# A change to a kernel

A Trainium2 kernel in raw Bass. Each change is traced through the code before it is run; then its result is given, and at the end why.

## The inputs

From the reference program:

~~~python
D_MODEL = 1024
BATCH = 1
SEQ = 128
DEPTH = 2
DEC_BATCH = 1
DEC_SEQ = 512
PAST_LEN = 128
GRID_W = 64
EPS = 1e-6
ROPE_BASE = 10000.0
Q_BLOCK = 128
N_BRANCH = 4
BRANCH_W = D_MODEL // 4
NA_HEADS = 4
NA_HEAD_DIM = 64
NA_KH = 8
NA_KW = 16
MLA_HEADS = 4
MLA_NOPE = 64
MLA_ROPE = 32
MLA_V = 64
MLA_Q_RANK = 384
MLA_KV_RANK = 256
DF_HEADS = 4
DF_HD = 32
DF_V = 64
SSM_HEADS = 4
SSM_P = 64
SSM_GROUPS = 2
SSM_N = 64
SSM_CONV = 3
SSM_CHUNK = 128
SSM_CONV_DIM = SSM_HEADS * SSM_P + 2 * SSM_GROUPS * SSM_N
N_EXPERTS = 16
EXPERT_FF = 1024
CAP_FACTOR = 2
IN_WIDTHS = (NA_HEADS * NA_HEAD_DIM, NA_HEADS * NA_HEAD_DIM, NA_HEADS * NA_HEAD_DIM,
             MLA_Q_RANK, MLA_KV_RANK, MLA_ROPE,
             DF_HEADS * 2 * DF_HD, DF_HEADS * 2 * DF_HD, DF_HEADS * DF_V,
             SSM_HEADS * SSM_P, SSM_HEADS * SSM_P, SSM_GROUPS * SSM_N, SSM_GROUPS * SSM_N, 2 * SSM_HEADS,
             N_BRANCH * D_MODEL)
IN_WIDTH = sum(IN_WIDTHS)
~~~

The reference program's inputs, by name, type and shape:

~~~text
x_prompt: float32 [1, 128, 1024]
x_sample: float32 [1, 512, 1024]
cache_na_k: float32 [1, 2, 128, 4, 64]
cache_na_v: float32 [1, 2, 128, 4, 64]
cache_mla_ckv: float32 [1, 2, 128, 256]
cache_mla_krope: float32 [1, 2, 128, 32]
cache_df_k: float32 [1, 2, 128, 4, 2, 32]
cache_df_v: float32 [1, 2, 128, 4, 64]
state_ssm: float32 [1, 2, 2, 4, 64, 64]
c: float32 [1, 1024]
c_ctx: float32 [1024]
mod_w: float32 [2, 1024, 6144]
mod_b: float32 [2, 6144]
norm1_g: float32 [2, 1024]
norm2_g: float32 [2, 1024]
w_in: float32 [2, 1024, 7080]
na_rel_bias: float32 [2, 4, 15, 31]
mla_q_norm_g: float32 [2, 384]
mla_kv_norm_g: float32 [2, 256]
mla_w_uq: float32 [2, 384, 384]
mla_w_ukv: float32 [2, 256, 512]
df_lambda: float32 [2, 4, 32]
df_subln_g: float32 [2, 64]
ssm_conv_w: float32 [2, 3, 512]
ssm_conv_b: float32 [2, 512]
ssm_dt_bias: float32 [2, 2, 4]
ssm_a_log: float32 [2, 2, 4]
ssm_d: float32 [2, 4]
ssm_norm_g: float32 [2, 256]
w_branch: float32 [2, 4, 256, 1024]
w_out: float32 [2, 1024, 1024]
router_w: float32 [2, 1024, 16]
exp_w_gate: float32 [2, 16, 1024, 1024]
exp_w_up: float32 [2, 16, 1024, 1024]
exp_w_down: float32 [2, 16, 1024, 1024]
final_norm_g: float32 [1024]
~~~

## The kernel

This version passes the check below. Parts that the changes do not touch are left out, as marked.

~~~python
import math
from contextlib import ExitStack, contextmanager
import numpy as np
import concourse.bass as bass
from concourse import mybir
F32 = mybir.dt.float32
F32R = mybir.dt.float32r
ALU = mybir.AluOpType
ACT = mybir.ActivationFunctionType
AXX = mybir.AxisListType.X
P = 128
D = 1024
KD = D // P
SAMPLE, PROMPT, CTX = 512, 128, 128
T = SAMPLE + PROMPT
NT = T // P
KEYS = SAMPLE + CTX + PROMPT
OWN_P = SAMPLE + CTX
DEPTH = 2
GRID_W = 64
ROWS = SAMPLE // GRID_W
EPS = 1e-6
HEADS = 4
# ... lines 24 to 26 left out
SLOTS = CAP_S + CAP_P
# ... lines 28 to 35 left out
class Count:
    def __init__(self, sem):
        self.sem, self.n = sem, 0
    def mark(self, ins):
        self.n += 1
        ins.then_inc(self.sem, 1)
        return self.n
    def link(self, eng, ins):
        self.mark(ins)
        eng.wait_ge(self.sem, self.n)
class Load:
    def __init__(self, sem):
        self.sem, self.n = sem, 0
# ... lines 49 to 58 left out
        def sem(name):
            s = own.enter_context(nc.semaphore(name + tag))
            sems.append(s.num)
            return s
# ... lines 63 to 75 left out
C_ID, C_LE, C_GE, C_ROT, C_BLK, C_ONE, C_SLOT, C_WIN = 0, 128, 256, 384, 512, 640, 768, 768 + SLOTS + 1
# ... lines 77 to 79 left out
V_MODB, V_N1, V_N2, V_QG, V_KVG, V_SUB, V_CW, V_CB, V_DTB, V_ALOG, V_SD, V_SG, V_LAM = (
# ... lines 81 to 97 left out
        g["ps"] = whole.enter_context(nc.psum_tensor("ps", [P, 8, 512], F32))
        g["cst"] = sb("cst", [P, C_END])
        g["x"] = sb("x", [P, KD, T])
        g["h"] = sb("h", [P, KD, T])
        g["vec"] = sb("vec", [P, V_END])
# ... lines 103 to 124 left out
                tensor(heads, "sz", [P, 2, T])
# ... lines 126 to 162 left out
IN_RAW, EXPERT_RAW = [P, 2, KD, 2 * P + 4], [P, 4, KD, 512]
# ... lines 164 to 178 left out
class Spread:
# ... lines 180 to 194 left out
        act.activation(self.tile[:, 0:1], self.g["cst"][:, C_ONE:C_ONE + 1], table)
# ... lines 196 to 200 left out
        v.tensor_scalar(self.tile[:], self.g["ps"][:, 6, 0:QW], 32.0 * 32.0 / D, 32.0 * 32.0 * EPS, ALU.mult, ALU.add).then_inc(self.ms_ready, 1)
    def reciprocal(self, v):
        v.wait_ge(self.root_ready, 1)
        v.reciprocal(self.tile[:], self.tile[:]).then_inc(self.rstd_ready, 1)
def spread_rows(pe, g, tile):
    for q in range(4):
        last = pe.matmul(spread_place(g)[:, q], g["cst"][32 * q:32 * q + 32, C_ONE:C_ONE + P], tile[32 * q:32 * q + 32], start=True, stop=True)
# ... lines 208 to 212 left out
def begin(nc, io, g):
    cond, silu, vec, x, h = g["cond"], g["silu"], g["vec"], g["x"], g["h"]
    with stage(nc, "") as (block, sem, sb):
        th = sb("cond_tanh", [P, KD, 2])
# ... lines 217 to 222 left out
        tanh_done, chain = sem("cond_tanh_done"), Count(sem("begin_vector_chain"))
# ... lines 224 to 237 left out
        def _(act):
            act.wait_ge(cond_loaded, 16)
            act.activation(th[:], cond[:], ACT.Tanh, scale=0.5).then_inc(tanh_done, 1)
            act.wait_ge(x_loaded, 16)
            for k in range(0, KD, 2):
                act.activation(h[:, k], x[:, k], ACT.Square).then_inc(sq_ready, 1)
            norm1.sqrt(act)
        @block.tensor
        def _(pe):
# ... lines 247 to 251 left out
            pe.wait_ge(chain.sem, 3)
# ... lines 253 to 272 left out
class Modulation:
    def __init__(self, io, g, layer, name, sem, sb, first, n, width, slots, bank, banks, held=0):
        self.io, self.g, self.layer, self.first, self.n, self.width = io, g, layer, first, n, width
        self.bank, self.banks, self.blocks = bank, banks, width // P
# ... lines 277 to 280 left out
        self.sums_done, self.rows_done, self.cols_done, self.added = (
            sem(name + "_mod_" + k) for k in ("sums_done", "rows_done", "cols_done", "added"))
# ... lines 283 to 320 left out
    def add_bias(self, v):
        a, z = self.first, self.first + self.blocks * self.n
        v.wait_ge(self.cols_done, self.n)
        v.tensor_tensor(self.g["mod"][:, a:z, :], self.columns_place().rearrange("p (a b) -> p a b", b=2),
                        self.g["vec"][:, V_MODB + a:V_MODB + z].unsqueeze(2).broadcast_to([P, z - a, 2]), ALU.add).then_inc(self.added, 1)
        v.wait_ge(self.added, 1)
    def gain(self, v, out, first, norm_gain):
        v.scalar_tensor_tensor(out=out, in0=self.g["mod"][:, first:first + KD, :], scalar=1.0,
                               in1=self.g["vec"][:, norm_gain:norm_gain + KD].unsqueeze(2).broadcast_to([P, KD, 2]),
                               op0=ALU.add, op1=ALU.mult).then_inc(self.added, 1)
MOD_AHEAD, MOD_CHUNKS = 16, 48
MOD_A = MOD_AHEAD // 4
PART_W, EVERY, FIRST = 512, 3, 5
QW = T // 4
def projections(nc, io, g, layer):
    ps, h, x, gain, shift = g["ps"], g["h"], g["x"], g["gs1"], g["mod"][:, 0:KD, :]
    kt, qt, v_sb, sx, sz = g["kt"], g["qt"], g["v"], g["sx"], g["sz"]
    cst = g["cst"]
    raw, raw_loaded = g["in_raw"], g["in_raw_loaded"]
    RAW, SPLIT, WV = 2, 2, IN_RAW[3]
    NU = FEATURE_UNITS + 2
    HALF = T // 2
# ... lines 343 to 356 left out
    with stage(nc, g["tag"]) as (block, sem, sb):
# ... lines 358 to 445 left out
        def _(v):
            def split_lo(i):
                v.wait_ge(w_hi_ready, i + 1)
                n = width(i)
                v.tensor_tensor(wlo[:, i % SPLIT, :, 0:n], raw[:, i % RAW, :, 0:n],
                                whi[:, i % SPLIT, :, 0:n].bitcast(F32), ALU.subtract).then_inc(w_lo_ready, 1)
            def normalise(k):
                v.tensor_tensor(quarters(h[:, k]), quarters(x[:, k]), spread_place(g), ALU.mult).then_inc(xn_ready, 1)
            def tokens_lo(k):
                v.wait_ge(h_hi_ready, k + 1)
                v.tensor_tensor(h_lo[:, k], h[:, k], h_hi[:, k].bitcast(F32), ALU.subtract).then_inc(h_lo_ready, 1)
            normalise(0)
            normalise(1)
            def first_lo(half, w_lo_done):
                v.wait_ge(first_hi_ready, half + 1)
                a = slice(half * (KD // 2), (half + 1) * (KD // 2))
                v.tensor_tensor(wlo[:, 0, a, 0:width(0)], raw[:, 0, a, 0:width(0)], whi[:, 0, a, 0:width(0)].bitcast(F32),
                                ALU.subtract).then_inc(w_lo_done, 1)
# ... lines 464 to 473 left out
        def _(act):
            def split_hi(i):
                act.wait_ge(raw_loaded[i % RAW], layer * (16 * NU // RAW) + 16 * (i // RAW + 1))
                if i >= SPLIT:
                    act.wait_ge(chunk_done, 2 * (i - SPLIT + 1))
                n = width(i)
                act.activation(whi[:, i % SPLIT, :, 0:n], raw[:, i % RAW, :, 0:n], ACT.Copy).then_inc(w_hi_ready, 1)
            def first_hi(half):
                act.wait_ge(raw_loaded[0], layer * (16 * NU // RAW) + 16)
                a = slice(half * (KD // 2), (half + 1) * (KD // 2))
                act.activation(whi[:, 0, a, 0:width(0)], raw[:, 0, a, 0:width(0)], ACT.Copy).then_inc(first_hi_ready, 1)
            first_hi(0)
            act.sem_inc(w_hi_ready, 1)
            for k in range(KD):
# ... lines 488 to 490 left out
                act.activation(h[:, k, 0:SAMPLE], h[:, k, 0:SAMPLE], ACT.Identity,
                               bias=shift[:, k, 0:1], scale=gain[:, k, 0:1]).then_inc(h_ready, 1)
                act.wait_ge(h_ready, k + 1)
                act.wait_ge(h_prompt_ready, k + 1)
                act.activation(h_hi[:, k], h[:, k], ACT.Copy).then_inc(h_hi_ready, 1)
# ... lines 496 to 506 left out
def latent_heads(nc, io, g, layer):
    ps, cst, vec, kt, qt, cq = g["ps"], g["cst"], g["vec"], g["kt"], g["qt"], g["cq"]
    qn, qr, kn, mv = g["qn"], g["qr"], g["kn"], g["mv"]
    SPLIT = ((0, SAMPLE, 0), (SAMPLE, T, OWN_P))
    def pair(b, n=T):
        return ps[:, b:b + 2].rearrange("p a b -> p (a b)")[:, 0:n]
    with stage(nc, g["tag"]) as (block, sem, sb):
# ... lines 514 to 547 left out
        def _(sp):
            up.start(sp, wuq[:], layer_row(io["w_uq"], layer).rearrange("(k p) n -> p k n", p=P))
            up.start(sp, wukv[:], layer_row(io["w_ukv"], layer).rearrange("(k p) n -> p k n", p=P))
            sp.dma_start(g["bias"][:], layer_row(io["bias"], layer)).then_inc(bias_loaded, 16)
# ... lines 552 to 556 left out
        def _(act):
# ... lines 558 to 564 left out
            for n in range(2):
                act.wait_ge(ms_ready, n + 1)
                act.activation(root[:, n], ms[:, n], ACT.Sqrt).then_inc(root_ready, 1)
            for i in range(NU):
                act.wait_ge(up_done, i + 1)
                for dst, a, z in units[i][0]:
                    act.activation(dst, pair(2 * ((i + 2) % 3), z), ACT.Copy).then_inc(up_copied, 1)
# ... lines 572 to 613 left out
        def _(v):
# ... lines 615 to 624 left out
            for n, width in ((0, QR), (1, KVR)):
                v.wait_ge(sums_done, n + 1)
                v.tensor_scalar(ms[:, n], ps[:, 4 + n, 0:QW], 32.0 * 32.0 / width, 32.0 * 32.0 * EPS, ALU.mult, ALU.add).then_inc(ms_ready, 1)
            for n in range(2):
                v.wait_ge(root_ready, n + 1)
                v.reciprocal(rstd[:, n], root[:, n]).then_inc(rstd_ready, 1)
# ... lines 631 to 644 left out
class Gates:
    KH = KD // 2
    HALF = T // 2
    def __init__(self, io, g, layer, name, sem, sb, first, bank, th):
        self.io, self.layer, self.first, self.th = io, layer, first, th
# ... lines 650 to 663 left out
    def store(self, sp, c):
        sp.wait_ge(self.tanh_done, 2 * c + 2)
        sp.dma_start(self.io["gate_rows"][self.first + c], self.th[:, c % 3]).then_inc(self.stored[c % 3], 16)
# ... lines 667 to 669 left out
    def split_hi(self, act, m):
        act.wait_ge(self.raw_loaded[m % 2], 16 * (m // 2 + 1))
        if m >= 3:
            c, kh = divmod(m - 3, 2)
            if kh == 0:
                act.wait_ge(self.first_used, c + 1)
            else:
                act.wait_ge(self.half_done, 2 * c + 2)
        act.activation(self.whi[:, m % 3], self.raw[:, m % 2], ACT.Copy).then_inc(self.w_hi_ready, 1)
    def split_lo(self, v, m):
        v.wait_ge(self.w_hi_ready, m + 1)
        v.tensor_tensor(self.wlo[:, m % 3], self.raw[:, m % 2], self.whi[:, m % 3].bitcast(F32), ALU.subtract).then_inc(self.w_lo_ready, 1)
    def half(self, pe, j):
# ... lines 683 to 698 left out
    def tanh(self, act, j):
# ... lines 700 to 703 left out
        act.activation(self.th[:, c % 3, o * self.HALF:(o + 1) * self.HALF], self.out, ACT.Tanh, scale=0.5).then_inc(self.tanh_done, 1)
ATTENTION_GATES = 20
def attention(nc, io, g, layer):
    ps, cst, vec, kt, qt, br = g["ps"], g["cst"], g["vec"], g["kt"], g["qt"], g["br"]
    qn, qr, kn, mv, vv, bias = g["qn"], g["qr"], g["kn"], g["mv"], g["v"], g["bias"]
# ... lines 709 to 722 left out
        units.append(dict(branch=branch, hd=hd, t=t, comp=comp, parts=parts, vals=vals, pair=pair,
                          scale=(64 ** -0.5, 96 ** -0.5, 32 ** -0.5)[branch],
                          biased=branch == NA and t < NT - 1,
                          last=branch != DF or comp == 1,
                          keys=(0, OWN_P) if t < NT - 1 else (OWN_P, KEYS)))
    for branch in (NA, MLA):
# ... lines 729 to 757 left out
    with stage(nc, g["tag"]) as (block, sem, sb):
# ... lines 759 to 777 left out
        chain = Count(sem("attention_vector_chain"))
# ... lines 779 to 841 left out
        def _(act):
# ... lines 843 to 856 left out
            def copy_turned(u):
# ... lines 858 to 862 left out
                act.activation(pt[:, o % 4, 0:n], ps[:, 4:6].rearrange("p a b -> p (a b)")[:, 0:n],
                               ACT.Copy).then_inc(turned_copied, 1)
# ... lines 865 to 878 left out
        def _(v):
# ... lines 880 to 925 left out
                v.tensor_copy(br[rows, x["branch"], x["hd"] // 2, x["t"] * P:(x["t"] + 1) * P],
                              ps[rows, out_bank, 0:P]).then_inc(pair_out_copied, 1)
            gates.split_lo(v, 0)
            gates.split_lo(v, 1)
            for i in range(NPAIR + 2):
# ... lines 931 to 940 left out
                if i + 2 < NG:
                    gates.split_lo(v, i + 2)
def ssm(nc, io, g, layer):
    ps, cst, vec, sx, sz, br = g["ps"], g["cst"], g["vec"], g["sx"], g["sz"], g["br"]
    CW = T + 2
    steps = [step for t in range(NT - 1) for step in ((0, t), (1, NT - 2 - t))] + [(0, NT - 1), (1, NT - 1)]
    NS = len(steps)
    with stage(nc, g["tag"]) as (block, sem, sb):
# ... lines 949 to 951 left out
        th = sb("conv_tanh", [P, 4, CW])
# ... lines 953 to 956 left out
        gm = sb("bc_masked", [P, NT, 2, 2, P])
        state = sb("state", [P, 2, 2, 2, 64])
        arep, seg, dec, mm = (sb(n, [P, 2, 4, P]) for n in ("a_rep", "seg", "dec", "mixing"))
        e0 = sb("exp_cum", [P, 3, 4, P])
# ... lines 961 to 974 stand in the diff
        df = br[:, 2]
        chain = Count(sem("ssm_vector_chain"))
        def last_col(dr):
            return P - 1 if dr == 0 else 0
# ... lines 979 to 995 left out
        def _(sp):
# ... lines 997 to 1005 left out
            sp.wait_ge(y_added, 2 * NS)
            sp.dma_start(layer_row(io["new_state"], layer), state[:, 1]).then_inc(state_out, 16)
            sp.wait_ge(state_out, 16)
        @block.scalar
        def _(act):
# ... lines 1011 to 1013 left out
            act.activation(thz, sz[:], ACT.Tanh, scale=0.5).then_inc(z_tanh, 1)
            gates.split_hi(act, 0)
            gates.split_hi(act, 1)
            act.activation(dsq, df, ACT.Square).then_inc(df_sq_ready, 1)
            act.wait_ge(df_ms_ready, 1)
            act.activation(drstd, drstd, ACT.Sqrt).then_inc(df_root_ready, 1)
            act.wait_ge(conv_ready, 1)
            act.activation(th[:], xc[:], ACT.Tanh, scale=0.5).then_inc(conv_tanh, 1)
# ... lines 1022 to 1027 left out
            for t in range(NT):
                act.wait_ge(tok_turned, t + 1)
                act.activation(xtok[:, t, :], ps[:, tok_bank(t), 0:384], ACT.Copy).then_inc(tok_copied, 1)
            def repeat(s):
# ... lines 1032 to 1034 left out
                act.activation(arep[:, s % 2], a8[:, t, 4 * dr:4 * dr + 4].unsqueeze(2).broadcast_to([P, 4, P]),
                               ACT.Copy).then_inc(rep_ready, 1)
            def gate_turn(js):
                for j in js:
                    gates.tanh(act, j)
                    if j + 2 < NG:
                        gates.split_hi(act, j + 2)
# ... lines 1042 to 1044 left out
            gates.split_hi(act, 4)
            for s in range(NS):
# ... lines 1047 to 1049 left out
                if s >= 3:
                    act.wait_ge(y_added, 2 * (s - 2))
# ... lines 1052 to 1054 left out
                if s >= 2:
                    act.wait_ge(mix_ready, s - 1)
                act.activation(we[:, s % 2], wd[:, s % 2], ACT.Exp).then_inc(w_ready, 1)
                act.wait_ge(seg_ready, s + 1)
                act.activation(dec[:, s % 2], seg[:, s % 2], ACT.Exp).then_inc(dec_ready, 1)
# ... lines 1060 to 1069 stand in the diff
                pool.wait_ge(dec_ready, 2 * s + 1)
                if s >= 2:
                    pool.wait_ge(y_done, s - 1)
                for gr in range(2):
                    lo = 64 * gr
# ... lines 1075 to 1078 left out
        def _(pe):
            gates.half(pe, 0)
# ... lines 1081 to 1085 left out
            gates.half(pe, 1)
# ... lines 1087 to 1093 left out
            gates.half(pe, 2)
# ... lines 1095 to 1117 left out
            def outputs(s):
# ... lines 1119 to 1121 left out
                if s >= 2:
                    pe.wait_ge(y_added, 2 * (s - 1))
# ... lines 1124 to 1130 left out
                pe.matmul(state_sums(s), xtok[:, t, 256:384], xw[:, s % 2].rearrange("p a b -> p (a b)"),
                          start=True, stop=True).then_inc(y_done, 1)
            for s in range(NS + 2):
                if s < NS:
                    decays(s)
                for j in gate_slots(s)[0:1]:
                    gates.half(pe, j)
                if s >= 2:
# ... lines 1139 to 1149 stand in the diff
            link(v.tensor_tensor(dtu[:], g["dtr"][:], vec[:, V_DTB:V_DTB + 8].unsqueeze(1).broadcast_to([P, NT, 8]), ALU.add))
            link(v.tensor_scalar(dtn[:], dtu[:], -1.0, None, ALU.mult))
            v.tensor_tensor(dtn[:], dtu[:], dtn[:], ALU.min).then_inc(dt_arg, 1)
            for c in range(4):
                if c in (1, 2):
                    gates.split_lo(v, c - 1)
                if c == 3:
                    v.wait_ge(df_sums_done, 1)
                    v.tensor_scalar(drstd[:, :, 0:SAMPLE], ps[:, 4:7:2, :], 1.0 / 64, EPS, ALU.mult, ALU.add)
                    v.tensor_scalar(drstd[:, :, SAMPLE:T], ps[:, 5, 0:2 * PROMPT].rearrange("p (a b) -> p a b", a=2), 1.0 / 64, EPS,
                                    ALU.mult, ALU.add).then_inc(df_ms_ready, 1)
                w = [vec[:, V_CW + 4 * tap + c:V_CW + 4 * tap + c + 1] for tap in range(3)]
                link(v.tensor_scalar(xc[:, c], sx[:, c, 0:CW], w[0], vec[:, V_CB + c:V_CB + c + 1], ALU.mult, ALU.add))
                link(v.scalar_tensor_tensor(out=xc[:, c], in0=sx[:, c, 1:1 + CW], scalar=w[1], in1=xc[:, c], op0=ALU.mult, op1=ALU.add))
                ins = v.scalar_tensor_tensor(out=xc[:, c], in0=sx[:, c, 2:2 + CW], scalar=w[2], in1=xc[:, c], op0=ALU.mult, op1=ALU.add)
                if c == 3:
                    ins.then_inc(conv_ready, 1)
                else:
                    chain.mark(ins)
            v.wait_ge(dt_exp, 1)
            v.tensor_scalar(dte[:], dte[:], 1.0, None, ALU.add).then_inc(dt_one, 1)
            def scale_df(c):
                link(v.reciprocal(drstd[:, c], drstd[:, c]))
                chain.mark(v.scalar_tensor_tensor(out=df[:, c], in0=df[:, c], scalar=sub[:, 0:1], in1=drstd[:, c],
                                                  op0=ALU.mult, op1=ALU.mult))
            v.wait_ge(df_root_ready, 1)
            link(v.tensor_scalar(sub[:], vec[:, V_SUB:V_SUB + 1], vec[:, V_LI + 1:V_LI + 2], None, ALU.mult))
# ... lines 1177 to 1179 left out
            v.tensor_tensor(xc[:], xc[:], th[:], ALU.mult).then_inc(conv_silu, 1)
# ... lines 1181 to 1230 left out
            def update(s):
                (dr, t), (banks, _) = steps[s], y_banks(s)
                lc = last_col(dr)
                v.wait_ge(y_done, s + 1)
                if s:
                    v.wait_ge(y_added, 2 * s)
                yt = y[:, :, t * P:(t + 1) * P]
                v.tensor_tensor(yt, yt, ps[:, banks[0]:banks[1] + 1, 0:P], ALU.add).then_inc(y_added, 1)
                for gr in range(2):
                    lo = 64 * gr
                    for m in range(2):
                        hd = 2 * gr + m
                        st = state[lo:lo + 64, t // 4, dr, m, :]
                        ins = v.scalar_tensor_tensor(out=st, in0=st, scalar=e0[lo:lo + 64, s % 3, hd, lc:lc + 1],
                                                     in1=state_sums(s)[lo:lo + 64, 64 * hd:64 * hd + 64], op0=ALU.mult, op1=ALU.add)
                        if hd == 3:
                            ins.then_inc(y_added, 1)
                        else:
                            chain.mark(ins)
            for s in range(NS + 2):
                if s < NS:
                    decays(s)
                for j in gate_slots(s)[0:1]:
                    if j + 2 < NG:
                        gates.split_lo(v, j + 2)
                if 1 <= s <= NS:
                    mixing(s - 1)
                for j in gate_slots(s)[1:2]:
                    if j + 2 < NG:
                        gates.split_lo(v, j + 2)
# ... lines 1261 to 1278 stand in the diff
    NU = (NC + KD) // PER
    HALF = T // 2
    HALVES = ((0, HALF, 0), (HALF, T, 1))
    PIECES = ((0, 0, HALF, 0), (0, HALF, SAMPLE, 1), (1, SAMPLE, T, 1))
    def pair(b):
        return ps[:, b:b + 2, 0:HALF]
    def halves(a):
        return a.rearrange("p (a b) -> p a b", a=2)
    with stage(nc, g["tag"]) as (block, sem, sb):
        raw = g["merge_raw"][:].rearrange("p a b c -> p (a b c)").rearrange("p (s k c) -> p s k c", s=RAW, k=KD)
# ... lines 1289 to 1295 stand in the diff
        wlo = sb("merge_w_lo", [P, SPLIT, KD, P], F32R)
        bm_hi = sb("branch_mix_hi", [P, KD + 2, T], F32R)
        bm_lo = sb("branch_mix_lo", [P, KD + 2, T], F32R)
        th = sb("gate_tanh_back", [P, THS, T])
        part_raw = g["mod_raw"]
# ... lines 1301 to 1303 left out
        after = {EVERY * i + FIRST: i for i in range(part.n)}
        assert EVERY * part.n + FIRST <= NC
        mix = h
        half_gate = sb("half_gate", [P, KD, 2])
        raw_loaded = [sem(f"merge_raw_loaded{i}") for i in range(RAW)]
        th_loaded = [sem(f"merge_gate_loaded{i}") for i in range(THS)]
        (x_loaded, br_hi_ready, br_lo_ready, w_hi_ready, w_lo_ready, added, mix_hi_ready, mix_lo_ready,
         proj_done, gated, out_done, x_added) = (
            sem("merge_" + n) for n in (
# ... lines 1313 to 1318 stand in the diff
            return split[:, c % SPLIT, 0:rows(c)], raw[:, c // PER % RAW, 0:rows(c), (c % PER) * P:(c % PER + 1) * P]
        def mix_slot(d):
            return d if d < 6 else d + 2
        @block.sync
        def _(sp):
            def load_raw(i):
                if i >= RAW:
                    sp.wait_ge(w_lo_ready, PER * (i - RAW + 1))
                W = PER * P
                if i * PER < NC:
                    n, c = divmod(i * W, D)
# ... lines 1330 to 1335 left out
            def load_gate(u):
                if THS <= u < THS + KD:
                    sp.wait_ge(gated, u - THS + 1)
                elif u >= THS + KD:
                    sp.wait_ge(added, u - THS - KD + 1)
                sp.dma_start(th[:, u % THS], io["gate_rows"][u]).then_inc(th_loaded[u % THS], 16)
# ... lines 1342 to 1345 left out
                load_gate(i)
            part.load(sp, 0)
            part.load(sp, 1)
            for u in range(THS, NC):
# ... lines 1350 to 1355 stand in the diff
                load_gate(u)
            for i in range(RAW + (NC - THS) // PER, NU):
                load_raw(i)
            sp.wait_ge(rw_init, 1)
# ... lines 1360 to 1366 left out
                    sp.wait_ge(w_lo_ready, NC + KD // 2 * (i + 1))
                    c = (2 + i) * PART_W
                    sp.dma_start(g["merge_raw"][:, i], src[:, :, c:c + PART_W]).then_inc(next_loaded, 16)
                sp.wait_ge(next_loaded, 64)
# ... lines 1371 to 1376 stand in the diff
                pe.matmul(dst, whi_, hi, start=first, stop=False)
                pe.matmul(dst, whi_, lo, start=False, stop=False)
                return pe.matmul(dst, wlo_, hi, start=False, stop=last)
            def square_sums(k):
                pe.wait_ge(sq_ready, k + 1)
                norm2.sums(pe, k, h[:, k])
            for u, (n, d) in enumerate(chunks):
                s = u % SPLIT
                pe.wait_ge(w_lo_ready, u + 1)
                if d == 0:
                    pe.wait_ge(br_lo_ready, 2 * n + 2)
                if u >= PAIRS:
                    pe.wait_ge(gated, u - PAIRS + 1)
                for k in range(2):
                    for a, z, o in HALVES:
# ... lines 1392 to 1397 stand in the diff
                    part.products(pe, after[u])
            part.columns(pe, part.n - 1)
            for d in range(KD):
                s = (NC + d) % SPLIT
# ... lines 1402 to 1404 left out
                else:
                    pe.wait_ge(gated, NC)
                for k in range(KD):
                    if d == 0:
                        pe.wait_ge(mix_lo_ready, k + 1)
                    for a, z, o in HALVES:
                        last = product(ps[:, 2 * (d % PAIRS) + o, 0:z - a], bm_hi[:, mix_slot(k), a:z], bm_lo[:, mix_slot(k), a:z],
                                       whi[:, s, k, :], wlo[:, s, k, :], k == 0, k == KD - 1)
                last.then_inc(out_done, 1)
                if d == BIAS_AT:
# ... lines 1415 to 1418 left out
                if d > BIAS_AT:
                    square_sums(d - BIAS_AT - 1)
            for k in range(KD - 1 - BIAS_AT, KD):
                square_sums(k)
            pe.wait_ge(bias_copied, 1)
            for q in range(4):
                last = pe.matmul(ps[32 * q:32 * q + 32, 4, 480:482], cst[0:32, C_ID:C_ID + 32], bias[0:32], start=True, stop=True)
# ... lines 1426 to 1437 left out
        def _(act):
            def split_hi(c):
                act.wait_ge(raw_loaded[c // PER % RAW], 16 * (c // PER // RAW + 1))
                last = c - SPLIT
                if last >= NC:
                    act.wait_ge(out_done, last - NC + 1)
                elif last >= 0:
                    act.wait_ge(proj_done, last + 1)
                hi, src = chunk_weights(whi, c)
                act.activation(hi, src, ACT.Copy).then_inc(w_hi_ready, 1)
            def mix_split_hi(d):
                act.wait_ge(added, 2 * KD + d + 1)
                if d == 0:
                    act.wait_ge(proj_done, 3 * KD)
                act.activation(bm_hi[:, mix_slot(d)], mix[:, d], ACT.Copy).then_inc(mix_hi_ready, 1)
            def branch_hi(k):
# ... lines 1454 to 1465 stand in the diff
            mix_split_hi(KD - 1)
            for c in range(NC + SPLIT, NC + KD):
                split_hi(c)
            norm2.load_table(act)
            for d in range(KD):
                act.wait_ge(x_added, d + 1)
                act.activation(h[:, d], x[:, d], ACT.Square).then_inc(sq_ready, 1)
            norm2.sqrt(act)
            act.wait_ge(norm2.rstd_ready, 1)
            act.activation(half_gate[:, 0, 0:1], cst[:, C_ONE:C_ONE + 1], ACT.Exp)
        @block.vector
        def _(v):
            def split_lo(c):
                v.wait_ge(w_hi_ready, c + 1)
                (lo, src), (hi, _) = chunk_weights(wlo, c), chunk_weights(whi, c)
                v.tensor_tensor(lo, src, hi.bitcast(F32), ALU.subtract).then_inc(w_lo_ready, 1)
            def mix_split_lo(d):
                v.wait_ge(mix_hi_ready, d + 1)
                v.tensor_tensor(bm_lo[:, mix_slot(d)], mix[:, d], bm_hi[:, mix_slot(d)].bitcast(F32), ALU.subtract).then_inc(mix_lo_ready, 1)
# ... lines 1485 to 1511 stand in the diff
            v.wait_ge(part.added, 2)
            v.wait_ge(rw_loaded, 16)
            for grp in range(2):
                v.scalar_tensor_tensor(out=rws[:, :, grp, :], in0=rw[:], scalar=32.0, in1=g["gs2"][:, :, grp:grp + 1].broadcast_to([P, KD, 32]),
                                       op0=ALU.mult, op1=ALU.mult).then_inc(rws_ready, 1)
            chain.link(v, v.tensor_scalar(half_gate[:], mod[:, 16:16 + KD, :], 0.5, None, ALU.mult))
            v.wait_ge(x_loaded, 16)
            for d in range(KD):
                v.wait_ge(out_done, d + 1)
                for grp, a, z, o in PIECES:
                    last = v.scalar_tensor_tensor(out=x[:, d, a:z], in0=ps[:, 2 * (d % PAIRS) + o, a - o * HALF:z - o * HALF],
                                                  scalar=half_gate[:, d, grp:grp + 1], in1=x[:, d, a:z], op0=ALU.mult, op1=ALU.add)
                last.then_inc(x_added, 1)
                if d + SPLIT < KD:
                    split_lo(NC + d + SPLIT)
                if d == BIAS_AT + 1:
                    v.wait_ge(bias_done, 1)
                    v.tensor_copy(bias[0:32], ps[0:32, 7, 480:482]).then_inc(bias_copied, 1)
            v.wait_ge(bias_done, 2)
            chain.link(v, v.tensor_copy(bias[:], ps[:, 4, 480:482]))
            v.tensor_tensor(bias[:, 1:2], bias[:, 1:2], bias[:, 0:1], ALU.subtract)
            norm2.mean(v)
            norm2.reciprocal(v)
def route(nc, io, g, layer):
    ps, cst, x, h, mod, pos, info, rms = (g[n] for n in ("ps", "cst", "x", "h", "mod", "pos", "tok_info", "rms2"))
    gain, shift, bias = g["gs2"], mod[:, 24:32, :], g["router_shift"]
# ... lines 1538 to 1544 left out
    with stage(nc, g["tag"]) as (block, sem, sb):
# ... lines 1546 to 1559 left out
        chain = Count(sem("route_vector_chain"))
# ... lines 1561 to 1565 left out
        def _(sp):
            for u in range(2):
                load_expert(sp, io, g, layer, 0, u // 2, u % 2, u)
            if more:
                sp.dma_start(g["vec"][:], layer_row(io["vec"], layer + 1)).then_inc(vec_loaded, 16)
            rows = io["tok_rows"].rearrange("(t p) d -> p t d", p=P)
            for half in range(2):
                sp.wait_ge(tok_copied, KD // 2 * (half + 1))
# ... lines 1574 to 1648 left out
        def _(act):
            act.wait_ge(spread_done, 1)
            act.activation(spread[:], spread_place(g), ACT.Copy).then_inc(spread_ready, 1)
            act.wait_ge(arg_ready, 1)
            act.activation(e[:], e[:], ACT.Exp).then_inc(exp_done, 1)
            def apply(k):
                act.wait_ge(xn_ready, k + 1)
                act.activation(h[:, k, 0:SAMPLE], h[:, k, 0:SAMPLE], ACT.Identity,
                               bias=shift[:, k, 0:1], scale=gain[:, k, 0:1]).then_inc(h_ready, 1)
                act.activation(h[:, k, SAMPLE:T], h[:, k, SAMPLE:T], ACT.Identity,
                               bias=shift[:, k, 1:2], scale=gain[:, k, 1:2]).then_inc(h_prompt_ready, 1)
            def copy_rows(i):
# ... lines 1661 to 1663 left out
                act.activation(part.rows[:, i % 2, :], part.sums(i), ACT.Copy).then_inc(part.rows_done, 1)
            apply(0)
            for k in range(KD):
# ... lines 1667 to 1670 left out
                act.activation(htok[:, :, k * P:(k + 1) * P],
                               ps[:, b:b + 2].rearrange("p a b -> p (a b)")[:, 0:T].rearrange("p (t d) -> p t d", t=NT),
                               ACT.Copy).then_inc(tok_copied, 1)
# ... lines 1674 to 1679 left out
        def _(v):
            link = lambda ins: chain.link(v, ins)
# ... lines 1682 to 1684 left out
            v.tensor_scalar(logit[HEAD:P, 32:QW], logit[HEAD:P, 32:QW], bias[HEAD:P, 1:2], None, ALU.add).then_inc(logit_ready, 1)
# ... lines 1686 to 1688 left out
            v.tensor_tensor(e[:], logits, mx[:].unsqueeze(2).broadcast_to([P, NT, NE]), ALU.subtract).then_inc(arg_ready, 1)
# ... lines 1690 to 1709 left out
def experts(nc, io, g, layer):
    ps, cst, rows, weight = (g[n] for n in ("ps", "cst", "rows", "weight"))
    RAW, SPLIT, KH = EXPERT_RAW[1], 4, KD // 2
# ... lines 1713 to 1725 left out
    with stage(nc, g["tag"]) as (block, sem, sb):
# ... lines 1727 to 1758 left out
        after = Spread(g, "exp", sem, behind[:, 0:QW])
# ... lines 1760 to 1808 left out
        def _(pool):
# ... lines 1810 to 1813 left out
            for e in range(2):
                pool.wait_ge(rows_ready, e + 1)
                gather(e)
                if e == 0:
                    pool.wait_ge(hi_ready, 1)
                    pool.tensor_tensor(wlo[:, 0], raw[:, 0, 0:KH], whi[:, 0].bitcast(F32), ALU.subtract).then_inc(first_lo_ready, 1)
# ... lines 1820 to 1832 left out
        def _(pe):
# ... lines 1834 to 1856 left out
            def expert(e, q, j, before_last, last_one):
# ... lines 1858 to 1861 left out
                else:
                    pe.wait_ge(xlo_ready, e + 2)
                    pe.wait_ge(gated, e + 1)
# ... lines 1865 to 1924 left out
            pe.sem_inc(split_free, SPLIT)
# ... lines 1926 to 1938 left out
        def _(act):
            def split_hi(e, q, j, u):
                i = part(j, u)
                act.wait_ge(raw_loaded[i % RAW], layer * (16 * NE * UNITS // RAW) + (q * (16 * 2 * UNITS // RAW) + 16 * (i // RAW + 1)))
                for kh in range(2):
                    act.wait_ge(split_free, halves(e, u) + (kh + 1))
                    act.activation(whi[:, (2 * i + kh) % SPLIT], raw[:, i % RAW, KH * kh:KH * kh + KH], ACT.Copy).then_inc(hi_ready, 1)
            def tokens_hi(nth, j):
                act.wait_ge(xe_turned, nth)
                act.activation(xhi[:, j].rearrange("p (a b) c -> p a (b c)", a=2), turned(4), ACT.Copy).then_inc(xhi_ready, 1)
            def gate(multiplied):
                act.wait_ge(split_free, multiplied + SPLIT)
                act.activation(hid, pair(0, SLOTS, FF), ACT.Tanh, scale=0.5).then_inc(gate_tanh, 1)
            def expert(e, q, j, before_last, last_one):
# ... lines 1953 to 1957 left out
                act.activation(hhi[:].rearrange("p (a b) c -> p a (b c)", a=2), turned(6), ACT.Copy).then_inc(hhi_ready, 1)
# ... lines 1959 to 1966 left out
                if last_one:
                    for i in range(2):
                        act.wait_ge(split_free, halves(e, NEXT0 + i + 1) + SPLIT)
                        act.activation(yhi[:, i * 512:(i + 1) * 512], ps[0:SLOTS, 6 + i, :], ACT.Copy, scale=weight[:, e:e + 1]).then_inc(yhi_ready, 1)
                    act.activation(behind[:, QW:QW + 1], cst[:, C_ONE:C_ONE + 1], ACT.Sqrt)
                    for k in range(KD):
                        act.wait_ge(x_added, k + 1)
                        act.activation(square[:, k], x[:, k], ACT.Square).then_inc(sq_ready, 1)
                    after.sqrt(act)
                    return
                act.wait_ge(split_free, halves(e, UNITS) + SPLIT)
# ... lines 1978 to 1993 left out
        def _(v):
            def split_lo(e, j, u, first=0, end=2):
                i = part(j, u)
                for kh in range(first, end):
                    s = (2 * i + kh) % SPLIT
                    v.wait_ge(hi_ready, halves(e, u) + (kh + 1))
                    v.tensor_tensor(wlo[:, s], raw[:, i % RAW, KH * kh:KH * kh + KH], whi[:, s].bitcast(F32),
                                    ALU.subtract).then_inc(lo_ready, 1)
            def tokens_lo(nth, j):
                v.wait_ge(xhi_ready, nth)
                v.tensor_tensor(xlo[:, j].rearrange("p (a b) c -> p a (b c)", a=2), turned(4),
                                xhi[:, j].bitcast(F32).rearrange("p (a b) c -> p a (b c)", a=2), ALU.subtract).then_inc(xlo_ready, 1)
            def gate(nth):
                v.wait_ge(gate_tanh, nth)
                v.scalar_tensor_tensor(out=hid, in0=hid, scalar=1.0, in1=pair(0, SLOTS, FF), op0=ALU.add, op1=ALU.mult).then_inc(gated, 1)
# ... lines 2009 to 2016 left out
            def last_lo(e, i):
                v.wait_ge(yhi_ready, i + 1)
                d = slice(i * 512, (i + 1) * 512)
                v.scalar_tensor_tensor(out=ylo[:, d], in0=ps[0:SLOTS, 6 + i, :], scalar=weight[:, e:e + 1], in1=yhi[:, d].bitcast(F32),
                                       op0=ALU.mult, op1=ALU.subtract).then_inc(ylo_ready, 1)
            def expert(e, q, j, before_last, last_one):
                if not last_one:
                    split_lo(e, j, NEXT0)
                v.wait_ge(split_free, halves(e, NEXT0) + SPLIT)
                v.wait_ge(gated, e + 1)
# ... lines 2027 to 2032 left out
                v.tensor_tensor(hlo[:].rearrange("p (a b) c -> p a (b c)", a=2), turned(6),
                                hhi[:].bitcast(F32).rearrange("p (a b) c -> p a (b c)", a=2), ALU.subtract).then_inc(hlo_ready, 1)
                if last_one:
# ... lines 2036 to 2043 left out
                    for k in range(KD):
                        v.wait_ge(added_done, k + 1)
                        for a, z, o in GROUP_COLUMNS:
                            ins = v.scalar_tensor_tensor(out=x[:, k, a:z], in0=ps[:, sum_banks(NT + k) + o, 0:z - a],
# ... lines 2048 to 2125 left out
def lay_out(a):
    L = DEPTH
# ... lines 2128 to 2167 left out
    bias = np.zeros((L, P, HEADS, 16, GRID_W), rel.dtype)
# ... lines 2169 to 2176 left out
def collect(r):
    y, nk, nv, ns = (np.asarray(r[f"out_{n}"]) for n in OUTS)
    L = DEPTH
# ... lines 2180 to 2201 left out
~~~

## The check

Each version is built for the chip and then run in the instruction-level simulator with its race detector on. The run must end, and the outputs must be finite and agree with the reference within bounds. A version can fail by a data race, a semaphore race, a deadlock, NaN or inf, wrong values, a read of memory that it has not written, or a refusal by the build. The simulator fills memory that was never written with NaN and refuses most reads of bytes that still belong to an earlier tile.

## Change 1, to the kernel above

~~~diff
--- before.py
+++ after.py
@@ -961,14 +961,13 @@
         cts = sb("c_scaled", [P, 2, 2, P])
         wd, we = sb("w_dif", [P, 2, 4]), sb("w_exp", [P, 2, 4])
         xw = sb("x_weighted", [P, 2, 4, 64])
-        ysq, yms, yroot = th[:, 0:2, 0:T], th[:, 2, 0:T], th[:, 3, 0:T]
         (state_loaded, conv_ready, conv_tanh, z_tanh, dt_arg, dt_exp, dt_one, dt_ln, conv_silu, tok_turned, tok_copied,
          a_ready, cum_done, bc_done, bc_read, rep_ready, along_done, seg_ready, dec_ready, wd_ready, w_ready, mix_ready,
-         y_done, y_added, ysq_ready, ysum_done, yms_ready, yroot_ready, gated_ready, state_out) = (
+         y_done, y_added, state_out) = (
             sem(n) for n in ("state_loaded", "conv_ready", "conv_tanh_done", "z_tanh_done", "dt_arg", "dt_exp", "dt_one", "dt_ln",
                              "conv_silu", "tok_turned", "tok_copied", "a_ready", "cum_done", "bc_done", "bc_read",
                              "rep_ready", "along_done", "seg_ready", "dec_ready", "wd_ready", "w_ready", "mix_ready",
-                             "y_done", "y_added", "ysq_ready", "ysum_done", "yms_ready", "yroot_ready", "gated_ready", "state_out"))
+                             "y_done", "y_added", "state_out"))
         cts_ready = sem("c_scaled_ready")
         df_sq_ready, df_sums_done, df_ms_ready, df_root_ready = (
             sem(n) for n in ("df_sq_ready", "df_sums_done", "df_ms_ready", "df_root_ready"))
@@ -1060,10 +1059,6 @@
                 gate_turn(gate_slots(s)[1:2])
             for s in (NS, NS + 1):
                 gate_turn(gate_slots(s))
-            act.wait_ge(gated_ready, 1)
-            act.activation(ysq, y, ACT.Square).then_inc(ysq_ready, 1)
-            act.wait_ge(yms_ready, 1)
-            act.activation(yroot, yms, ACT.Sqrt).then_inc(yroot_ready, 1)
         @block.gpsimd
         def _(pool):
             for s, (dr, t) in enumerate(steps):
@@ -1139,11 +1134,6 @@
                     outputs(s - 2)
                 for j in gate_slots(s)[1:2]:
                     gates.half(pe, j)
-            pe.wait_ge(ysq_ready, 1)
-            for a, z, bank in ((0, SAMPLE, 2), (SAMPLE, T, 3)):
-                for c in range(2):
-                    last = pe.matmul(ps[:, bank, 0:z - a], cst[:, C_ONE:C_ONE + P], ysq[:, c, a:z], start=(c == 0), stop=(c == 1))
-            last.then_inc(ysum_done, 1)
         @block.vector
         def _(v):
             link = lambda ins: chain.link(v, ins)
@@ -1261,18 +1251,11 @@
                 if s >= 2:
                     update(s - 2)
             v.wait_ge(y_added, 2 * NS)
-            v.tensor_tensor(y, y, sz[:], ALU.mult).then_inc(gated_ready, 1)
-            v.wait_ge(ysum_done, 1)
-            v.tensor_scalar(yms, ps[:, 2:4].rearrange("p a b -> p (a b)")[:, 0:T], 1.0 / 256, EPS, ALU.mult, ALU.add).then_inc(yms_ready, 1)
-            v.wait_ge(yroot_ready, 1)
-            link(v.reciprocal(yroot, yroot))
-            for c in range(2):
-                chain.mark(v.scalar_tensor_tensor(out=br[:, 3, c, :], in0=y[:, c, :], scalar=vec[:, V_SG + c:V_SG + c + 1],
-                                                  in1=yroot, op0=ALU.mult, op1=ALU.mult))
+            chain.mark(v.tensor_tensor(y, y, sz[:], ALU.mult))
 def merge(nc, io, g, layer):
     ps, x, h, mod = g["ps"], g["x"], g["h"], g["mod"]
     cst = g["cst"]
-    BIAS_AT = 4
+    BIAS_AT, Y_AT = 4, 1
     RAW, SPLIT, PER, THS, PAIRS = 4, 4, 2, 4, 3
     chunks = [(n, d) for n in range(4) for d in range(KD)]
     NC = len(chunks)
@@ -1289,7 +1272,10 @@
         rw = sb("router_w", [P, KD, 32])
         rws = sb("router_w_scaled", [P, KD, 2, 32])
         norm2 = Spread(g, "n2", sem, g["rms2"])
-        bias = g["router_shift"]
+        bias, vec = g["router_shift"], g["vec"]
+        ysq, y, yroot = x[:, 0:2], x[:, 6:8], x[:, 4]
+        ysq_ready, ysum_done, yms_ready, yroot_ready, y_scaled = (
+            sem("merge_" + n) for n in ("ysq_ready", "ysum_done", "yms_ready", "yroot_ready", "y_scaled"))
         rw_init, rw_loaded, rws_ready, sq_ready, bias_done, bias_copied = (
             sem("merge_" + n) for n in ("rw_init", "rw_loaded", "rws_ready", "sq_ready", "bias_done", "bias_copied"))
         whi = sb("merge_w_hi", [P, SPLIT, KD, P], F32R)
@@ -1313,6 +1299,7 @@
                 "x_loaded", "br_hi_ready", "br_lo_ready", "w_hi_ready", "w_lo_ready", "added", "mix_hi_ready",
                 "mix_lo_ready", "proj_done", "gated", "out_done", "x_added"))
         chain = Count(sem("merge_vector_chain"))
+        ysum = ps[:, 6:8]
         def rows(c):
             return 2 if c < NC else KD
         def chunk_weights(split, c):
@@ -1350,6 +1337,7 @@
                 if u - THS in after and after[u - THS] + 2 < part.n:
                     part.load(sp, after[u - THS] + 2)
                 if u == NC - 2:
+                    sp.wait_ge(y_scaled, 2)
                     sp.dma_start(x[:], io["x_keep"]).then_inc(x_loaded, 16)
                 if u % PER == 0:
                     load_raw(RAW + (u - THS) // PER)
@@ -1371,6 +1359,10 @@
         @block.gpsimd
         def _(pool):
             pool.memset(rw[:], 0.0).then_inc(rw_init, 1)
+            for u, (n, d) in enumerate(chunks):
+                if n:
+                    pool.wait_ge(gated, u + 1)
+                    pool.tensor_tensor(mix[:, d], mix[:, d], th[:, u % THS], ALU.add).then_inc(added, 1)
         @block.tensor
         def _(pe):
             def product(dst, hi, lo, whi_, wlo_, first, last):
@@ -1392,6 +1384,12 @@
                         last = product(ps[:, 2 * (u % PAIRS) + o, 0:z - a], bm_hi[:, 2 * n + k, a:z], bm_lo[:, 2 * n + k, a:z],
                                        whi[:, s, k, :], wlo[:, s, k, :], k == 0, k == 1)
                 last.then_inc(proj_done, 1)
+                if u == Y_AT:
+                    pe.wait_ge(ysq_ready, 1)
+                    for a, z, bank in ((0, SAMPLE, 0), (SAMPLE, T, 1)):
+                        for c in range(2):
+                            last = pe.matmul(ysum[:, bank, 0:z - a], cst[:, C_ONE:C_ONE + P], ysq[:, c, a:z], start=(c == 0), stop=(c == 1))
+                    last.then_inc(ysum_done, 1)
                 if u in after:
                     if after[u]:
                         part.columns(pe, after[u] - 1)
@@ -1454,12 +1452,18 @@
                 act.activation(bm_hi[:, k], h[:, k], ACT.Copy).then_inc(br_hi_ready, 1)
             branch_hi(0)
             branch_hi(1)
-            split_hi(0)
-            for k in range(2, KD):
+            for c in range(SPLIT):
+                split_hi(c)
+            act.activation(ysq, y, ACT.Square).then_inc(ysq_ready, 1)
+            for k in range(2, 6):
                 branch_hi(k)
-            for c in range(1, SPLIT):
-                split_hi(c)
+            act.wait_ge(yms_ready, 1)
+            act.activation(yroot, yroot, ACT.Sqrt).then_inc(yroot_ready, 1)
             for u, (n, d) in enumerate(chunks):
+                if u == 2 * KD:
+                    act.wait_ge(y_scaled, 2)
+                    branch_hi(6)
+                    branch_hi(7)
                 if n == 3 and d:
                     mix_split_hi(d - 1)
                 split_hi(u + SPLIT)
@@ -1485,27 +1489,39 @@
             def branch_lo(k):
                 v.wait_ge(br_hi_ready, k + 1)
                 v.tensor_tensor(bm_lo[:, k], h[:, k], bm_hi[:, k].bitcast(F32), ALU.subtract).then_inc(br_lo_ready, 1)
+            def scale_y(half):
+                a = slice(half * HALF, (half + 1) * HALF)
+                chain.link(v, v.reciprocal(yroot[:, a], yroot[:, a]))
+                for c in range(2):
+                    last = v.scalar_tensor_tensor(out=h[:, 6 + c, a], in0=y[:, c, a], scalar=vec[:, V_SG + c:V_SG + c + 1], in1=yroot[:, a],
+                                                  op0=ALU.mult, op1=ALU.mult)
+                last.then_inc(y_scaled, 1)
             branch_lo(0)
             branch_lo(1)
-            split_lo(0)
-            for k in range(2, KD):
+            for c in range(SPLIT):
+                split_lo(c)
+            for k in range(2, 6):
                 branch_lo(k)
-            for c in range(1, SPLIT):
-                split_lo(c)
             for u, (n, d) in enumerate(chunks):
                 v.wait_ge(th_loaded[u % THS], 16 * (u // THS + 1))
                 v.wait_ge(proj_done, u + 1)
                 dst = mix[:, d] if n == 0 else th[:, u % THS]
                 v.scalar_tensor_tensor(out=halves(dst), in0=halves(th[:, u % THS]), scalar=1.0, in1=pair(2 * (u % PAIRS)),
                                        op0=ALU.add, op1=ALU.mult).then_inc(gated, 1)
-                if n:
-                    v.wait_ge(gated, u + 1)
-                    v.tensor_tensor(mix[:, d], mix[:, d], th[:, u % THS], ALU.add).then_inc(added, 1)
                 if u in after:
                     part.copy(v, after[u])
                 if n == 3 and d:
                     mix_split_lo(d - 1)
                 split_lo(u + SPLIT)
+                if u == Y_AT + 1:
+                    v.wait_ge(ysum_done, 1)
+                    v.tensor_scalar(yroot, ysum.rearrange("p a b -> p (a b)")[:, 0:T], 1.0 / 256, EPS, ALU.mult, ALU.add).then_inc(yms_ready, 1)
+                if u in (KD, KD + 3):
+                    v.wait_ge(yroot_ready, 1)
+                    scale_y((u - KD) // 3)
+                if u == 2 * KD:
+                    branch_lo(6)
+                    branch_lo(7)
             mix_split_lo(KD - 1)
             part.add_bias(v)
             part.gain(v, g["gs2"][:], 32, V_N2)
~~~

### Trace

1. The diff, in order.
 - ssm views and semaphores: `ysq, yms, yroot` (views of `th`) and five semaphores go.
 - ssm scalar, tensor: the Square/Sqrt tail and the bank 2/3 sums matmuls go.
 - ssm vector: the tail shrinks to `chain.mark(v.tensor_tensor(y, y, sz[:], ALU.mult))`.
 - merge constants: `Y_AT = 1`.
 - merge names: `ysq = x[:, 0:2]`, `y = x[:, 6:8]`, `yroot = x[:, 4]`, five new semaphores, `ysum = ps[:, 6:8]`.
 - merge sync: a wait `y_scaled >= 2` before x is reloaded at u = 30.
 - merge gpsimd: the `mix += th` adds move here, for chunks 8 to 31, incrementing `added`.
 - merge tensor: at u = 1, the sums of `ysq` go into banks 6 and 7.
 - merge scalar: splits 0 to 3 come first, then Square, `branch_hi(2..5)`, a wait on `yms_ready`, Sqrt, then the chunk loop; `branch_hi(6)` and `(7)` move to u = 16.
 - merge vector: `scale_y` writes `h[:, 6 + c]`; the wait on `gated` and the add go; the mean square is taken at u = 2, scaling at u = 8 and 11, `branch_lo(6)` and `(7)` at u = 16.

2. ssm tail. With the removed blocks go the waits on `gated_ready`, `ysq_ready`, `ysum_done`, `yms_ready` and `yroot_ready`, all of which served only that tail. `v.wait_ge(y_added, 2 * NS)` still stands before the product. Where ssm's `y` lives, and how a stage closes, are in lines left out. That merge's `x[:, 6:8]` is the same storage is therefore not shown by a printed line.

3. Gpsimd adds. For u = 8, `pool.wait_ge(gated, 9)` follows the vector product into `th[:, 0]` and, earlier in that queue, the product into `mix[:, 0]` at u = 0. All operands are SBUF, which GpSimd may access. Reload of a th slot: `load_gate(12)` waits `added >= 12 - 4 - 8 + 1 = 1`, the add of chunk 8, which used slot 0. For u = 31 the wait is `added >= 20`, the add of chunk 27, slot 3. `mix_split_hi(0)` waits `added >= 17`, the add of chunk 24. These counts agree.

4. Tensor hunk. Chunk pairs use banks 0 to 5 (`PAIRS = 3`), so banks 6 and 7 do not meet chunk products. `ysum[:, 0, 0:512]` is one bank and `[:, 1, 0:128]` part of the next; each group opens with `start=(c == 0)`. The operands are F32 SBUF tiles. PE at u = 1 waits `ysq_ready >= 1`; does scalar reach the Square unaided? Its preceding work is `branch_hi(0)`, `(1)` and `split_hi(0..3)`. For c under 4, `last = c - SPLIT` is negative, so those splits wait only on raw loads. The Square is reachable, and PE can pass u = 1.

5. Scalar order against vector order. After the Square and `branch_hi(2..5)`, scalar executes:
 `act.wait_ge(yms_ready, 1)`
 before the loop that contains `split_hi(u + SPLIT)`. Up to that wait `w_hi_ready` has been incremented by `split_hi(0)` to `split_hi(3)`, so it stands at 4. No other printed instruction of merge increments it: branch halves increment `br_hi_ready`, mix halves `mix_hi_ready`.

6. Who increments `yms_ready`? Only vector, under `if u == Y_AT + 1`, that is at u = 2, after that iteration's `split_lo(u + SPLIT)`. Vector by hand:
 - Before the loop: `branch_lo(0)`, `(1)` need `br_hi_ready` 1 and 2; `split_lo(0..3)` need `w_hi_ready` 1 to 4; `branch_lo(2..5)` need `br_hi_ready` 3 to 6. Scalar supplies all of these before its wait.
 - u = 0: waits on `th_loaded[0] >= 16` and `proj_done >= 1`, then the product, `gated` = 1. 0 is not in `after`, whose first key is 5. Then `split_lo(4)`: `v.wait_ge(w_hi_ready, c + 1)` asks for 5.
 - `w_hi_ready` is 4. The fifth increment is `split_hi(4)`, scalar's u = 0 trip, which lies behind `act.wait_ge(yms_ready, 1)`.
 - Vector cannot reach u = 2 without passing `split_lo(4)`, `(5)` and `(6)`, needing 5, 6 and 7.

7. Could anything else break the circle? Vector waits in program order for `w_hi_ready >= 5`; scalar waits for `yms_ready >= 1`. The Trainium skill's page on PSUM states that the ScalarE and VectorE queues are strict FIFO, so neither later instruction can overtake a blocked one. PE does not help: it can do chunks 0 to 2 and the sums at u = 1, then at u = 3 needs `gated >= 1`, which holds, and `w_lo_ready >= 4`, which also holds; at u = 4 it needs `w_lo_ready >= 5` and stops. None of PE, sync or gpsimd increments either semaphore in the printed lines. The cycle is scalar to vector and back, on every schedule, at the first trip.

8. Remaining places: `scale_y` and `mix`. The unchanged line `mix = h` makes `h[:, 6]` and `h[:, 7]` the accumulators from u = 6 and 7 on. `scale_y` at u = 8 and 11 would overwrite them with the scaled branch, losing the first terms. Pool would then add chunk 14 into `h[:, 6]`, while scalar's `branch_hi(6)` at u = 16 has passed only `y_scaled >= 2` and `proj_done >= 16`. The latter implies `gated >= 13`, short of the 15 that Pool's chunk 14 needs. So that read and write are unordered, and the values would be wrong as well. All of this lies beyond the point where vector stops at u = 0.

9. Banks 6 and 7 against `part.products` at u = 5: `gated >= 3` there precedes vector's read of `ysum` at u = 2. The bank of `part` and the waits inside `products` are left out, so nothing is concluded.

10. The sync wait `y_scaled >= 2` at u = 30 correctly follows the last reads of `y` and `yroot` in program terms, but is never satisfied while vector is stuck.

11. Weighing: the circular wait of steps 5 to 7 is certain on every schedule and is met in merge's first chunk. The overwrite of `mix` and the race at u = 14 to 16 would come later and are not reached. The forecast is a hang: scalar held on `yms_ready`, vector on `w_hi_ready >= 5`.

Verdict before the run: it deadlocks (chance of passing: 2 in 100).

### Result

The version deadlocked.

~~~text
DeadlockException: Deadlock detected!
simulate(): machine quiescent with 19 timeline(s) still parked — deadlock:
  core 0 I-7501: parked on SemWait { wait: SyncWait { sync_type: semaphore, id: 120, ant_name: Some("merge_gated0"), wait_mode: sem_ge_imm, wait_value: Some(2), wait_reg: None }, receive_overhead_ns: 0 }
  core 0 I-7613: parked on SemWait { wait: SyncWait { sync_type: semaphore, id: 120, ant_name: Some("merge_gated0"), wait_mode: sem_ge_imm, wait_value: Some(9), wait_reg: None }, receive_overhead_ns: 35 }
  core 0 I-7722: parked on SemWait { wait: SyncWait { sync_type: semaphore, id: 125, ant_name: Some("merge_w_lo_ready0"), wait_mode: sem_ge_imm, wait_value: Some(5), wait_reg: None }, receive_overhead_ns: 12 }
[cut]
~~~

## Trying a fix

Steps 5 to 7 found this hang. In the cut message, `merge_w_lo_ready0` 5 is PE's chunk 4, `merge_gated0` 9 Pool's first add and 2 sync's `load_gate(5)`. Sqrt must follow `split_hi(6)`; step 8's overwrite needs scaling inside `y`.

~~~diff
--- before.py
+++ after.py
@@ -1338,5 +1338,5 @@
                     part.load(sp, after[u - THS] + 2)
                 if u == NC - 2:
-                    sp.wait_ge(y_scaled, 2)
+                    sp.wait_ge(br_lo_ready, KD)
                     sp.dma_start(x[:], io["x_keep"]).then_inc(x_loaded, 16)
                 if u % PER == 0:
@@ -1385,4 +1385,6 @@
                                        whi[:, s, k, :], wlo[:, s, k, :], k == 0, k == 1)
                 last.then_inc(proj_done, 1)
+                if u == FIRST:
+                    pe.wait_ge(yms_ready, 1)
                 if u == Y_AT:
                     pe.wait_ge(ysq_ready, 1)
@@ -1450,5 +1452,5 @@
                 act.activation(bm_hi[:, mix_slot(d)], mix[:, d], ACT.Copy).then_inc(mix_hi_ready, 1)
             def branch_hi(k):
-                act.activation(bm_hi[:, k], h[:, k], ACT.Copy).then_inc(br_hi_ready, 1)
+                act.activation(bm_hi[:, k], (h if k < 6 else x)[:, k], ACT.Copy).then_inc(br_hi_ready, 1)
             branch_hi(0)
             branch_hi(1)
@@ -1458,7 +1460,8 @@
             for k in range(2, 6):
                 branch_hi(k)
-            act.wait_ge(yms_ready, 1)
-            act.activation(yroot, yroot, ACT.Sqrt).then_inc(yroot_ready, 1)
             for u, (n, d) in enumerate(chunks):
+                if u == Y_AT + 2:
+                    act.wait_ge(yms_ready, 1)
+                    act.activation(yroot, yroot, ACT.Sqrt).then_inc(yroot_ready, 1)
                 if u == 2 * KD:
                     act.wait_ge(y_scaled, 2)
@@ -1489,10 +1492,10 @@
             def branch_lo(k):
                 v.wait_ge(br_hi_ready, k + 1)
-                v.tensor_tensor(bm_lo[:, k], h[:, k], bm_hi[:, k].bitcast(F32), ALU.subtract).then_inc(br_lo_ready, 1)
+                v.tensor_tensor(bm_lo[:, k], (h if k < 6 else x)[:, k], bm_hi[:, k].bitcast(F32), ALU.subtract).then_inc(br_lo_ready, 1)
             def scale_y(half):
                 a = slice(half * HALF, (half + 1) * HALF)
                 chain.link(v, v.reciprocal(yroot[:, a], yroot[:, a]))
                 for c in range(2):
-                    last = v.scalar_tensor_tensor(out=h[:, 6 + c, a], in0=y[:, c, a], scalar=vec[:, V_SG + c:V_SG + c + 1], in1=yroot[:, a],
+                    last = v.scalar_tensor_tensor(out=y[:, c, a], in0=y[:, c, a], scalar=vec[:, V_SG + c:V_SG + c + 1], in1=yroot[:, a],
                                                   op0=ALU.mult, op1=ALU.mult)
                 last.then_inc(y_scaled, 1)
~~~

Scalar issues `split_hi(6)` at u = 2 before waiting at u = 3, so vector reaches the mean square. Scaling in `y` spares `mix`, and `br_lo_ready >= 8` holds the x reload until both halves are split. `gated >= 3` does not order the `ysum` read before `part.products`, which likely uses those banks; the new PE wait does. The storage of ssm's `y` stays the unprinted risk. All counts close, so a pass is the likelier outcome. Chance of passing: 82 in 100.

The patched version failed with a data race.

~~~text
RaceCondition: Single-core race (core 0)
WRITE(h) without proper synchronization with prior op READ(h) which is DVE instruction #799, but this WRITE is only synchronized with DVE instructions through #797.
Prior Instruction I-9088 : DVE TensorTensor wait:S[merge_br_hi_ready0]>=3 out=[dt.float32r@branch_mix_lo0_set+1280:[[6400, 128], [1, 640]]] in=[dt.float32@h_set+1280:[[5120, 128], [1, 640]], dt.float32@branch_mix_hi0_set+1280:[[6400, 128], [1, 640]]] op=AluOpType.subtract  update:S[merge_br_lo_ready0]++1
[cut]
~~~

### A second try, on top of the first

The deadlock is gone, so the first cause held; the patch fell short of a race behind it. The message names DVE #799, `branch_lo(2)` reading `h[:, 2]`: its wait is 3 and its offset 1280 is 2 * 640. Change 1 moved `split_lo(0..3)` before `branch_lo(2..5)`. In that order #797 is `split_lo(2)` and #798 `split_lo(3)`. At u = 2 the write into `mix[:, 2]`, which is `h[:, 2]`, waits for `proj_done >= 3`, and PE's third chunk waits only for `w_lo_ready >= 3`, that is #797. Chunk 3's `w_lo_ready >= 4` covers only #798, and `branch_lo(3)` is #800, but PE's `gated >= 1` at u = 3, the chunk 0 product behind `branch_lo(5)`, covers it. From u = 4 on, `split_lo(4)` covers all branch halves. The message is cut after the prior instruction, so the writer is identified from these counts. A repair can make vector wait for its own six branch halves; one wait before the loop serves chunk 2 and keeps the new order.

~~~diff
--- before.py
+++ after.py
@@ -1506,4 +1506,5 @@
             for k in range(2, 6):
                 branch_lo(k)
+            v.wait_ge(br_lo_ready, 6)
             for u, (n, d) in enumerate(chunks):
                 v.wait_ge(th_loaded[u % THS], 16 * (u // THS + 1))
~~~

All six increments come from vector instructions ahead of the wait, fed by `branch_hi(0..5)`, which scalar issues before its loop, so no circle forms. Increments 7 and 8 come later in vector's own queue, so they are ordered after the wait. Pool's repeated adds to one `mix[:, d]` are ordered through `added`, `load_gate` and `gated`. The remaining risks are the unprinted place of ssm's `y` and storage shared in left-out lines. Chance of passing: 86 in 100.

The patched version passed the check.

The pass confirms that the patched version neither deadlocks nor races in the simulator; it was not run on a chip. It cures both faults and keeps the change. The first forecast's "All counts close" was false: chunk 2 raced. "Change 1 moved `split_lo(0..3)`" is wrong: only 1 to 3 moved. The PE wait at `FIRST`, a guess about `part`'s bank, was never tested alone.

## Why change 1 failed

The rule for the hang is from the code: a wait must not precede, on its own queue, the work its producer needs. The skill page on PSUM gives ScalarE and VectorE strict FIFO queues, so a chip would hang too (not run). Before the change, the wait for the root's input stood in ssm's tail, where VectorE needed no merge split to answer it.

The second fault has its own rule, which is the check's, and the race report applies it: a VectorE compute instruction's overwrite has to be ordered after an earlier VectorE compute instruction's read by a wait or an explicit drain, even though both are VectorE's. Several VectorE instructions stand between this read and this write in a strict FIFO queue; whether a chip would show the fault was not run. A count covers only what was issued up to its increment. Before the change, `split_lo(1)` to `(3)` followed every `branch_lo`. The `proj_done` wait of each chunk from 1 on therefore covered all branch reads as well, and chunk 0 was covered by PE's wait for `br_lo_ready`. The reordering removed that cover for chunk 2 without putting a wait in its place.

The trace in hindsight. The forecast was right. Steps 5 to 7 decided it and hold.

Step 8's second fault holds by the code: `h[:, 6]` is written at u = 6 and overwritten by `scale_y` at u = 8, and `branch_hi(6)` is not ordered with Pool's chunk 14. The failing run never got there (not run). The patched version has neither: `scale_y` writes `y[:, c, a]`, and the branch halves 6 and 7 read `x[:, k]`.

The trace did not find the race that the first try uncovered. Step 6 walks vector in its new order, but only for the waits it has to pass. No step recounts which branch reads the `w_lo_ready` increments still cover, and the write into `mix[:, 2]` lost its cover.

Steps 2 and 9 left the storage of ssm's `y` and the bank of `part` open. The pass, with values in bounds, supports `x[:, 6:8]` as that storage. It does not settle the bank, since the patched version orders PE either way.

To carry over. When a wait is placed ahead of a software-pipelined loop, walk the producing engine up to its increment and list each value it needs from the waiting engine's own loop. Here three later splits stood behind the wait. When instructions are reordered, also recount which earlier reads each counted increment still covers.
